# mLSTM decay hand-off between the Pool and Activation engines: counting of the argument semaphore and reuse of the decay buffers

A Trainium2 kernel in raw Bass, reviewed for correctness before it was run.

## The reference

~~~python
import jax
import jax.numpy as jnp
from jax import lax
import numpy as np
D_MODEL = 1024
BATCH = 1
SEQ = 512
DEPTH = 2
CTX_LEN = 256
GRID_W = 64
D_MIX = D_MODEL
ML_HEADS = 4
ML_DV = D_MIX // (2 * ML_HEADS)
ML_DK = ML_DV // 2
ML_CHUNK = 64
CONV_W = 5
NA_HEADS = 8
NA_DH = (D_MIX - ML_HEADS * ML_DV) // NA_HEADS
NA_WIN_H = 8
NA_WIN_W = 16
NA_QB = 16
NA_BAND_W = 2 * NA_WIN_W
ROPE_BASE = 10000.0
PEER_HEADS = 8
PEER_NKEYS = 128
PEER_EXPERTS = PEER_NKEYS * PEER_NKEYS
PEER_TOPK = 16
PEER_DKEY = 256
PEER_TB = 128
N_MOD = 6
ML_QK_W = 2 * ML_HEADS * ML_DK
ML_V_W = ML_HEADS * ML_DV
ML_G_W = 4 * ML_HEADS
NA_W = NA_HEADS * NA_DH
D_IN = ML_QK_W + 2 * ML_V_W + ML_G_W + 3 * NA_W
DEEPNORM_ALPHA = (2.0 * DEPTH) ** 0.25
DEEPNORM_BETA = (8.0 * DEPTH) ** -0.25
LN_EPS = 1e-5
kernel_name = 'hybrid_mlstm_natten_peer_dit'
def _layer_norm(x, w, b):
    xf = x.astype(jnp.float32)
    mu = xf.mean(-1, keepdims=True)
    var = jnp.square(xf - mu).mean(-1, keepdims=True)
    return ((xf - mu) * lax.rsqrt(var + LN_EPS) * w + b).astype(x.dtype)
def _modulation(cond, w, b):
    return jnp.split(jax.nn.silu(cond) @ w + b, N_MOD, axis=-1)
def _heads(t, h):
    return t.reshape(t.shape[0], t.shape[1], h, -1).transpose(0, 2, 1, 3)
def _merge_heads(t):
    return t.transpose(0, 2, 1, 3).reshape(t.shape[0], t.shape[2], -1)
def _split_in(p):
    sizes = (ML_QK_W, ML_V_W, ML_V_W, ML_G_W, NA_W, NA_W, NA_W)
    offs = [0]
    for s in sizes:
        offs.append(offs[-1] + s)
    return [p[..., a:b] for a, b in zip(offs[:-1], offs[1:])]
def _centred_dwconv(x, w):
    return lax.conv_general_dilated(
        x, w[:, None, :].astype(x.dtype), window_strides=(1,),
        padding=[(CONV_W // 2, CONV_W // 2)],
        dimension_numbers=('NWC', 'WIO', 'NWC'), feature_group_count=x.shape[-1])
def _axial_rope(t):
    T, d = t.shape[2], t.shape[-1]
    pos = jnp.arange(T)
    n_freq = d // 4
    inv = ROPE_BASE ** (-jnp.arange(n_freq, dtype=jnp.float32) / n_freq)
    ang = jnp.concatenate([(pos // GRID_W)[:, None] * inv, (pos % GRID_W)[:, None] * inv], -1)
    cos, sin = jnp.cos(ang), jnp.sin(ang)
    t1, t2 = t[..., : d // 2], t[..., d // 2:]
    return jnp.concatenate([t1 * cos - t2 * sin, t1 * sin + t2 * cos], -1).astype(t.dtype)
def _chunked(t):
    return t.reshape(t.shape[:2] + (t.shape[2] // ML_CHUNK, ML_CHUNK) + t.shape[3:])
def _mlstm_states(k, v, log_i, log_f, state):
    kc, vc = _chunked(k), _chunked(v)
    li, lf = _chunked(log_i), _chunked(log_f)
    b = jnp.cumsum(lf, axis=-1)
    b_last = b[..., -1]
    a = b_last[..., None] - b + li
    m_loc = a.max(-1)
    w = jnp.exp(a - m_loc[..., None])
    c_loc = jnp.einsum('bhcs,bhcsv,bhcsk->bhcvk', w, vc, kc)
    n_loc = jnp.einsum('bhcs,bhcsk->bhck', w, kc)
    def step(carry, xs):
        C, n, m = carry
        C_l, n_l, m_l, bl = xs
        m_new = jnp.maximum(bl + m, m_l)
        s_old = jnp.exp(bl + m - m_new)
        s_loc = jnp.exp(m_l - m_new)
        C_new = s_old[..., None, None] * C + s_loc[..., None, None] * C_l
        n_new = s_old[..., None] * n + s_loc[..., None] * n_l
        return (C_new, n_new, m_new), (C, n, m)
    front = lambda t: jnp.moveaxis(t, 2, 0)
    final, (c_in, n_in, m_in) = lax.scan(step, state, (front(c_loc), front(n_loc), front(m_loc), front(b_last)))
    back = lambda t: jnp.moveaxis(t, 0, 2)
    return (back(c_in), back(n_in), back(m_in)), final
def _mlstm_outputs(q, k, v, log_i, log_f, incoming):
    c_in, n_in, m_in = incoming
    qc, kc, vc = _chunked(q), _chunked(k), _chunked(v)
    li, lf = _chunked(log_i), _chunked(log_f)
    b = jnp.cumsum(lf, axis=-1)
    dmat = b[..., :, None] - b[..., None, :] + li[..., None, :]
    lower = jnp.tril(jnp.ones((ML_CHUNK, ML_CHUNK), bool))
    dmat = jnp.where(lower, dmat, -jnp.inf)
    m_inter = b + m_in[..., None]
    m_j = jnp.maximum(m_inter, dmat.max(-1))
    s = jnp.einsum('bhcjk,bhcsk->bhcjs', qc, kc) * jnp.exp(dmat - m_j[..., None])
    inter = jnp.exp(m_inter - m_j)
    num = jnp.einsum('bhcjs,bhcsv->bhcjv', s, vc) + inter[..., None] * jnp.einsum('bhcvk,bhcjk->bhcjv', c_in, qc)
    den = s.sum(-1) + inter * jnp.einsum('bhck,bhcjk->bhcj', n_in, qc)
    h = num / jnp.maximum(jnp.abs(den), jnp.exp(-m_j))[..., None]
    return h.reshape(h.shape[:2] + (-1, h.shape[-1]))
def _mlstm_bidir(qx, kx, vx, gx, qc, kc, vc, gc, need_ctx):
    B_ = qx.shape[0]
    f32 = jnp.float32
    zero = (jnp.zeros((B_, ML_HEADS, ML_DV, ML_DK), f32), jnp.zeros((B_, ML_HEADS, ML_DK), f32),
            jnp.zeros((B_, ML_HEADS), f32))
    hx, hc = [], []
    for d in range(2):
        o = (lambda t: t) if d == 0 else (lambda t: jnp.flip(t, axis=2))
        li_c, lf_c = o(gc[2 * d]), o(jax.nn.log_sigmoid(gc[2 * d + 1]))
        li_x, lf_x = o(gx[2 * d]), o(jax.nn.log_sigmoid(gx[2 * d + 1]))
        inc_c, final_c = _mlstm_states(o(kc), o(vc), li_c, lf_c, zero)
        inc_x, _ = _mlstm_states(o(kx), o(vx), li_x, lf_x, final_c)
        hx.append(o(_mlstm_outputs(o(qx), o(kx), o(vx), li_x, lf_x, inc_x)))
        if need_ctx:
            hc.append(o(_mlstm_outputs(o(qc), o(kc), o(vc), li_c, lf_c, inc_c)))
    return hx[0] + hx[1], (hc[0] + hc[1] if need_ctx else None)
def _head_norm(h, w):
    mu = h.mean(-1, keepdims=True)
    var = jnp.square(h - mu).mean(-1, keepdims=True)
    return _merge_heads((h - mu) * lax.rsqrt(var + LN_EPS)) * w
def _neighbourhood_attention(qx, kx, vx, qc, kc, vc, rpb, need_ctx):
    B_, T, _ = qx.shape
    rows = T // GRID_W
    kh = min(NA_WIN_H, rows)
    scale = NA_DH ** -0.5
    grid = lambda t: t.reshape(B_, rows, GRID_W, NA_HEADS, NA_DH).transpose(0, 3, 1, 2, 4)
    qg, kg, vg = grid(qx * scale), grid(kx), grid(vx)
    qh_c, kh_c, vh_c = _heads(qc * scale, NA_HEADS), _heads(kc, NA_HEADS), _heads(vc, NA_HEADS)
    n_cb = GRID_W // NA_QB
    q_cols = np.arange(GRID_W).reshape(n_cb, NA_QB)
    band_cols = np.clip(q_cols[:, :1] - NA_WIN_W // 2, 0, GRID_W - NA_BAND_W) + np.arange(NA_BAND_W)
    win_lo = np.clip(q_cols - NA_WIN_W // 2, 0, GRID_W - NA_WIN_W)[..., None]
    col_ok = (band_cols[:, None, :] >= win_lo) & (band_cols[:, None, :] < win_lo + NA_WIN_W)
    col_idx = np.clip(band_cols[:, None, :] - q_cols[..., None], 1 - NA_WIN_W, NA_WIN_W - 1) + NA_WIN_W - 1
    n_loc = kh * NA_BAND_W
    def row_block(r):
        r0 = jnp.clip(r - kh // 2, 0, rows - kh)
        k_band = lax.dynamic_slice_in_dim(kg, r0, kh, axis=2)[:, :, :, band_cols]
        v_band = lax.dynamic_slice_in_dim(vg, r0, kh, axis=2)[:, :, :, band_cols]
        q_blk = lax.dynamic_index_in_dim(qg, r, axis=2, keepdims=False).reshape(B_, NA_HEADS, n_cb, NA_QB, NA_DH)
        row_idx = r0 + jnp.arange(kh) - r + NA_WIN_H - 1
        bias = rpb[:, row_idx[None, None, :, None], col_idx[:, :, None, :]]
        s_loc = jnp.einsum('bhcqd,bhicjd->bhcqij', q_blk, k_band).astype(jnp.float32) + bias
        s_loc = jnp.where(col_ok[:, :, None, :], s_loc, -jnp.inf)
        s_ctx = jnp.einsum('bhcqd,bhnd->bhcqn', q_blk, kh_c).astype(jnp.float32)
        p = jax.nn.softmax(jnp.concatenate([s_loc.reshape(s_loc.shape[:4] + (n_loc,)), s_ctx], -1), axis=-1)
        p = p.astype(vx.dtype)
        out = (jnp.einsum('bhcqij,bhicjd->bhcqd', p[..., :n_loc].reshape(s_loc.shape), v_band)
               + jnp.einsum('bhcqn,bhnd->bhcqd', p[..., n_loc:], vh_c))
        return out.reshape(B_, NA_HEADS, GRID_W, NA_DH)
    out = lax.map(row_block, jnp.arange(rows))
    yx = out.transpose(1, 0, 3, 2, 4).reshape(B_, T, NA_W)
    yc = None
    if need_ctx:
        pc = jax.nn.softmax(jnp.einsum('bhnd,bhmd->bhnm', qh_c, kh_c).astype(jnp.float32), axis=-1)
        yc = _merge_heads(jnp.einsum('bhnm,bhmd->bhnd', pc.astype(vc.dtype), vh_c))
    return yx, yc
def _hybrid_mixer(ux, uc, w_in, b_gate, conv_w, ml_norm_w, rpb, w_out, need_ctx):
    f32 = jnp.float32
    px, pc = ux @ w_in, uc @ w_in
    def prep(p, rope):
        qk, v, o, g, nq, nk, nv = _split_in(p)
        qk = jax.nn.silu(_centred_dwconv(qk, conv_w)).astype(f32)
        q = _heads(qk[..., : ML_QK_W // 2], ML_HEADS)
        k = _heads(qk[..., ML_QK_W // 2:], ML_HEADS) * ML_DK ** -0.5
        if rope:
            q, k = _axial_rope(q), _axial_rope(k)
        gates = (g.astype(f32) + b_gate).reshape(g.shape[:2] + (4, ML_HEADS)).transpose(2, 0, 3, 1)
        return q, k, _heads(v.astype(f32), ML_HEADS), o, gates, nq, nk, nv
    qx, kx, vx, ox, gx, nqx, nkx, nvx = prep(px, True)
    qc, kc, vc, oc, gc, nqc, nkc, nvc = prep(pc, False)
    hx, hc = _mlstm_bidir(qx, kx, vx, gx, qc, kc, vc, gc, need_ctx)
    ml_x = (_head_norm(hx, ml_norm_w) * jax.nn.sigmoid(ox.astype(f32))).astype(ux.dtype)
    na_x, na_c = _neighbourhood_attention(nqx, nkx, nvx, nqc, nkc, nvc, rpb, need_ctx)
    yx = jnp.concatenate([ml_x, na_x], -1) @ w_out
    yc = None
    if need_ctx:
        ml_c = (_head_norm(hc, ml_norm_w) * jax.nn.sigmoid(oc.astype(f32))).astype(uc.dtype)
        yc = jnp.concatenate([ml_c, na_c], -1) @ w_out
    return yx, yc
def _peer(u, wq, sub_keys, up, down):
    B_, T, D = u.shape
    def block(ub):
        tb = ub.shape[0]
        q = (ub @ wq).reshape(tb, PEER_HEADS, 2, PEER_DKEY // 2)
        s1 = jnp.einsum('thd,hnd->thn', q[:, :, 0], sub_keys[:, 0])
        s2 = jnp.einsum('thd,hnd->thn', q[:, :, 1], sub_keys[:, 1])
        t1, i1 = lax.top_k(s1, PEER_TOPK)
        t2, i2 = lax.top_k(s2, PEER_TOPK)
        cand = (t1[..., :, None] + t2[..., None, :]).reshape(tb, PEER_HEADS, PEER_TOPK * PEER_TOPK)
        cidx = (i1[..., :, None] * PEER_NKEYS + i2[..., None, :]).reshape(tb, PEER_HEADS, PEER_TOPK * PEER_TOPK)
        top, pos = lax.top_k(cand, PEER_TOPK)
        eidx = jnp.take_along_axis(cidx, pos, -1).reshape(tb, PEER_HEADS * PEER_TOPK)
        g = jax.nn.softmax(top.astype(jnp.float32), axis=-1).reshape(tb, -1).astype(ub.dtype)
        act = jax.nn.gelu(jnp.einsum('td,tkd->tk', ub, up[eidx]))
        return jnp.einsum('tk,tkd->td', g * act, down[eidx])
    y = lax.map(block, u.reshape(B_ * T // PEER_TB, PEER_TB, D))
    return y.reshape(B_, T, D)
def setup_inputs(seed: int = 0) -> dict:
    key = jax.random.key(seed)
    ks = jax.random.split(key, 20)
    f32 = jnp.float32
    def nrm(k, shape, scale):
        return scale * jax.random.normal(k, shape, f32)
    L = DEPTH
    gate_base = jnp.repeat(jnp.array([0.0, 3.0, 0.0, 3.0], f32), ML_HEADS)
    return {
        'x': nrm(ks[0], (BATCH, SEQ, D_MODEL), 1.0),
        'c': nrm(ks[1], (BATCH, D_MODEL), 1.0),
        'ctx': nrm(ks[2], (BATCH, CTX_LEN, D_MODEL), 1.0),
        'c_ctx': nrm(ks[3], (D_MODEL,), 1.0),
        'ada_w': nrm(ks[4], (L, D_MODEL, N_MOD * D_MODEL), D_MODEL ** -0.5),
        'ada_b': nrm(ks[5], (L, N_MOD * D_MODEL), 0.02),
        'w_in': nrm(ks[6], (L, D_MODEL, D_IN), D_MODEL ** -0.5),
        'b_gate': gate_base + nrm(ks[7], (L, ML_G_W), 0.1),
        'conv_w': nrm(ks[8], (L, CONV_W, ML_QK_W), CONV_W ** -0.5),
        'ml_norm_w': 1.0 + nrm(ks[9], (L, ML_V_W), 0.1),
        'na_rpb': nrm(ks[10], (L, NA_HEADS, 2 * NA_WIN_H - 1, 2 * NA_WIN_W - 1), 0.1),
        'w_out': nrm(ks[11], (L, D_MIX, D_MODEL), DEEPNORM_BETA * D_MIX ** -0.5),
        'ln1_w': 1.0 + nrm(ks[12], (L, D_MODEL), 0.1),
        'ln1_b': nrm(ks[13], (L, D_MODEL), 0.02),
        'peer_wq': nrm(ks[14], (L, D_MODEL, PEER_HEADS * PEER_DKEY), D_MODEL ** -0.5),
        'peer_keys': nrm(ks[15], (L, PEER_HEADS, 2, PEER_NKEYS, PEER_DKEY // 2), (PEER_DKEY // 2) ** -0.5),
        'peer_up': nrm(ks[16], (L, PEER_EXPERTS, D_MODEL), D_MODEL ** -0.5),
        'peer_down': nrm(ks[17], (L, PEER_EXPERTS, D_MODEL), DEEPNORM_BETA),
        'ln2_w': 1.0 + nrm(ks[18], (L, D_MODEL), 0.1),
        'ln2_b': nrm(ks[19], (L, D_MODEL), 0.02),
    }
def reference(x, c, ctx, c_ctx, ada_w, ada_b, w_in, b_gate, conv_w, ml_norm_w, na_rpb, w_out,
              ln1_w, ln1_b, peer_wq, peer_keys, peer_up, peer_down, ln2_w, ln2_b):
    for l in range(DEPTH):
        need_ctx = l < DEPTH - 1
        sh1, sc1, g1, sh2, sc2, g2 = _modulation(c[:, None, :], ada_w[l], ada_b[l])
        csh1, csc1, cg1, csh2, csc2, cg2 = _modulation(c_ctx[None, None, :], ada_w[l], ada_b[l])
        ux = x * (1.0 + sc1) + sh1
        uc = ctx * (1.0 + csc1) + csh1
        yx, yc = _hybrid_mixer(ux, uc, w_in[l], b_gate[l], conv_w[l], ml_norm_w[l], na_rpb[l], w_out[l], need_ctx)
        x = _layer_norm(DEEPNORM_ALPHA * x + g1 * yx, ln1_w[l], ln1_b[l])
        fx = _peer(x * (1.0 + sc2) + sh2, peer_wq[l], peer_keys[l], peer_up[l], peer_down[l])
        x = _layer_norm(DEEPNORM_ALPHA * x + g2 * fx, ln2_w[l], ln2_b[l])
        if need_ctx:
            ctx = _layer_norm(DEEPNORM_ALPHA * ctx + cg1 * yc, ln1_w[l], ln1_b[l])
            fc = _peer(ctx * (1.0 + csc2) + csh2, peer_wq[l], peer_keys[l], peer_up[l], peer_down[l])
            ctx = _layer_norm(DEEPNORM_ALPHA * ctx + cg2 * fc, ln2_w[l], ln2_b[l])
    return x
_drawn_inputs = setup_inputs
def setup_inputs(seed=0):
    import zlib
    import numpy as np
    out = dict(_drawn_inputs(seed))
    spreads = {}
    factors = {'na_rpb': 4.967}
    for name, (base, spread) in spreads.items():
        noise = np.random.default_rng([zlib.crc32(name.encode()), seed]).standard_normal(out[name].shape)
        drawn = base * np.exp(spread * noise) if base else spread * noise
        out[name] = jnp.asarray(drawn.astype(out[name].dtype))
    for name, factor in factors.items():
        out[name] = (out[name] * factor).astype(out[name].dtype)
    return out
~~~

## The kernel before

This version failed with a semaphore race:

~~~text
SemaphoreRace: Pool (I-20590) increments semaphore 204:mixer.arg_ready from 12 to 13 and is not ordered after Activation (I-15888)'s wait for it >= 10, which can be met by Pool (I-20583) (incremented it to 10) and also by this update: on hardware the wait may pass after either.
~~~

Parts that the change does not touch are left out, as marked.

~~~python
import itertools
from contextlib import ExitStack
import numpy as np
import concourse.bass as bass
from concourse import mybir
F32 = mybir.dt.float32
U32 = mybir.dt.uint32
BF16 = mybir.dt.bfloat16
ALU = mybir.AluOpType
ACT = mybir.ActivationFunctionType
AX = mybir.AxisListType
P = 128
D = 1024
KD = D // P
L = 2
CTX, SEQ = 256, 512
NT, NCT = (CTX + SEQ) // P, CTX // P
T = CTX + SEQ
GRID_W = 64
ROWS = SEQ // GRID_W
MLH, DV, DK = 4, 128, 64
NAH, DH = 8, 64
QB, BAND, WIN = 16, 32, 16
NBAND = GRID_W // QB
BAND_LO = [min(max(b * QB - WIN // 2, 0), GRID_W - BAND) for b in range(NBAND)]
LOC = ROWS * BAND
N_MOD = 6
SH1, SC1, G1, SH2, SC2, G2 = range(N_MOD)
D_IN = 3088
COL_ML, COL_V, COL_O, COL_G, COL_NQ, COL_NK, COL_NV = 0, 512, 1024, 1536, 1552, 2064, 2576
PH, NKEY, TOPK = 8, 128, 16
NEXP = NKEY * NKEY
ALPHA = (2.0 * L) ** 0.25
EPS = 1e-5
LOWEST = -3.0e38
MASKED = -1.0e30
RING = 8
EARLY = 2
EXP_AT, NORM_AT = 11, 14
OPEN_EXP_AT, OPEN_NORM_AT, OPEN_LAST_NORM_AT = 9, 11, 2
LEAD = 2
ADA_GROUP = 4 * 512
ADA_GROUPS = L * N_MOD * D // ADA_GROUP
ADA_PER_LAYER = ADA_GROUPS // L
ADA_FIRST_JOB = 17
ADA_STRIDE = KD + 1
# ... lines 47 to 55 left out
C_ID, C_ROT, C_TRI, C_IOTA, C_KEEP, C_MASK, C_COS, C_SIN, C_END = 0, 128, 256, 512, 528, 528, 1552, 2064, 2576
def shape_constants():
# ... lines 58 to 68 left out
    for b in range(NBAND):
# ... lines 70 to 73 left out
        c[:, C_MASK + b * LOC:C_MASK + (b + 1) * LOC] = np.tile(np.where(ok, 0.0, MASKED), (1, ROWS))
# ... lines 75 to 127 left out
SECTIONS = (COL_NQ, COL_NK, COL_O, COL_NV, COL_V, COL_ML)
BANDS_SECTION = SECTIONS.index(COL_NV)
SLICES = 4
PIECES = 4
CTX_AT = NT - NCT
SCORE_PLAN = {(CTX_AT - 1, 5): ((0,), 5, 13), (CTX_AT - 1, 6): ((1, 2), 0, 16), (CTX_AT - 1, 7): ((3, 4), 0, 16),
              (CTX_AT, 0): ((5, 6, 7), 0, 14), (CTX_AT, 1): ((8, 9, 10), 2, 16), (CTX_AT, 2): ((11, 12, 13), 0, 16),
              (CTX_AT, 3): ((14, 15), 0, 8)}
SCORE_SLOTS = 5
LAST_TURN_AT = 14
TURN_X = (CTX_AT, 3, 8)
FIRST_AHEAD = (CTX_AT, 4, 2)
AHEAD_TWO = (5, 12)
SECTION_GAP = 2
# ... lines 142 to 169 left out
ACCUMULATORS = ((0, 1), (6, 7))
# ... lines 171 to 174 left out
OFF_F = [sum(6 - m for m in range(i)) * P for i in range(6)]
OFF_B = [0, 5 * P, 11 * P, 12 * P, 14 * P, 17 * P]
N_BLK = 21 * P
# ... lines 178 to 185 left out
SETTLE_AT = ((10, 12, 14), (10, 12), (10, 11, 13))
MODULATE_AT = (11, 14)
MODULATE_EARLY = (1, 3)
SQRT_AT = 14
TURN_UNIT, TURN_AT, TURNED_AT = 4, 6, 13
KEY_AT = 5
DIAGS = 4
FOLDS = 4 * PH
FOLD_AT = (1, 3, 5, 7)
FOLD_EVAC_AT = (3, 5, 7, 9)
LATE_KEY_AT = 11
def attention_pairs(l):
    return [(b, c) for b in range(NBAND + (NCT if l < L - 1 else 0)) for c in range(NAH // 2)]
JOB_SLOTS = 4
OUT_BANK = (6, 7)
# ... lines 201 to 216 left out
BAND_DMAS = NBAND * (P // BAND)
# ... lines 218 to 235 left out
def build(nc, xin, cT, consts, ada_w, ada_b, w_in, wg, bg, convw, ml_norm_w, bias, w_out, ln1, wqT, keysT,
          updown, ln2, mod_d, negm_d, out):
    with ExitStack() as ctx:
        def sb(name, shape, dt=F32):
            return ctx.enter_context(nc.sbuf_tensor(name, shape, dt))
        X = sb("X", [P, NT, D])
        CN = sb("CN", [P, C_KEEP])
# ... lines 243 to 248 left out
        ARENA_W = 46176
# ... lines 250 to 351 left out
        H = r(NT, 512)
# ... lines 353 to 393 left out
        VML_SCORES = -(-(sigo_at - ahead_scores_at) // (2 * NKEY))
# ... lines 395 to 444 left out
        WO_SLOTS, MIX_SLOTS = KD * D // (2 * D), KD * T // (2 * D)
# ... lines 446 to 448 left out
        psum = ctx.enter_context(nc.psum_tensor("psum", [P, 8, 512], F32))
        ps = [psum[:, i, :] for i in range(8)]
        sems = {}
        def sem(name):
            if name not in sems:
                sems[name] = ctx.enter_context(nc.semaphore(name))
# ... lines 455 to 474 left out
        STORED_GROUPS = [n for n in range(1, ADA_GROUPS) if n % ADA_PER_LAYER]
        @block.sync
        def _(e):
# ... lines 478 to 487 left out
            for l in range(L):
# ... lines 489 to 560 left out
                for n in range(2 * NBAND):
                    if n == 2:
                        e.wait_ge(sem("mixer.num_ready"), MLH * (NT - (0 if l < L - 1 else NCT)))
                        e.dma_start(wo[:], w_out[l].rearrange("(k p) n -> p k n", p=P)).then_inc(sem("experts.wo_loaded"), 16)
                    if n >= 2:
# ... lines 566 to 601 left out
        def _(e):
# ... lines 603 to 628 left out
            for l in range(L):
# ... lines 630 to 716 left out
                def head_sums(h, j):
# ... lines 718 to 723 left out
                    for d, src, at in ((0, list(range(j + 1)), at_f), (1, b_sources(j), at_b)):
                        for i in src:
                            mm = e.matmul(bank[:, d * (DV + 1):(d + 1) * (DV + 1)], WD2[h % 2][:, d, at(i, j):at(i, j) + P],
                                          vml[:, i, h, :], start=(i == src[0]), stop=(i == src[-1]))
                    mm.then_inc(sem("mixer.num_ready"), 1)
                pairs, items = attention_pairs(l), turn_items(l)
                def scores(p):
# ... lines 731 to 891 left out
                        e.wait_ge(sem(f"ahead.slice_loaded{j % SLICES}"), 16 * (j // SLICES + 1))
                    if x == 0 and k == 0:
                        if a < 2:
                            e.wait_ge(sem("ahead.score_kept"), 2 * PH - 1 + a)
                        else:
                            e.wait_ge(sem("ahead.u_kept"), KD - 3 + a)
                    if x == 0 and a == 0:
                        e.wait_ge(sem("ahead.u_kept"), k + 1)
                    if x >= 1 and k == 0:
                        e.wait_ge(sem("ahead.kept"), PIECES * (x - 1) + a + 1)
                    bank, w = ps[2 + a][:], wslice[:, j % SLICES, :]
                    if SECTIONS[x] in (COL_V, COL_O, COL_NV):
                        mm = e.matmul(bank, uTx[:, k, a * P:(a + 1) * P], w, start=(k == 0), stop=(k == KD - 1), skip_group_check=True)
                    else:
                        mm = e.matmul(bank, w[:, a * P:(a + 1) * P], uTx[:, k, :], start=(k == 0), stop=(k == KD - 1), skip_group_check=True)
                    if a == PIECES - 1:
                        mm.then_inc(sem("ahead.slice_mm"), 1)
                def weigh_quarters(t, n, k, first, last):
                    e.wait_ge(sem("experts.diag_ready"), n + (k + 1))
                    for hf in range(2):
                        for i in range(2):
                            rows, o = slice(64 * i, 64 * i + 64), 64 * (i ^ hf)
                            mm = e.matmul(ps[ACCUMULATORS[t % 2][hf]][o:o + 64, :], diag[rows, k % DIAGS, rows],
                                          ring[k % RING][rows, D + hf * 512:D + (hf + 1) * 512], start=first, stop=last, skip_group_check=True)
                    mm.then_inc(sem("experts.slot_done"), 1)
                def ahead_unit(t, h):
                    un = t * PH + h
                    for k in range(TOPK):
                        if (t, h, k) == (CTX_AT, 0, LAST_TURN_AT):
                            turn_u(CTX_AT + 1)
                        for n, kk in scores_in_slot(t, h, k):
                            ahead_score(n, kk)
                        if (t, h) == TURN_X[0:2] and 0 <= k - TURN_X[2] < KD:
                            turn_x(k - TURN_X[2])
                        for x, y, a in ahead_at.get(slot_number(t, h, k), ()):
                            section_mm(x, y, a)
                        (weigh_quarters if t >= CTX_AT else weigh)(t, un * TOPK, k, h == 0 and k == 0, h == PH - 1 and k == TOPK - 1)
                def folding_unit(h, turn=None):
                    for k in range(TOPK):
                        if k == TURN_AT and turn is not None:
                            turn_u(turn)
                        if k in FOLD_AT:
                            fold(h + LEAD + 1, FOLD_AT.index(k))
                        if k == LATE_KEY_AT:
                            e.wait_ge(sem("experts.wk_evac"), 4 * (h + LEAD + 2))
                            e.wait_ge(sem("experts.route_read"), h + LEAD + 2)
                            key_scores(h + LEAD + 1, ps[2])
                        if h or k >= EARLY:
                            weigh(0, h * TOPK, k)
                def tile(t, more):
                    if t >= 2:
                        e.wait_ge(sem("experts.acc_free"), t)
                    last = PH - 1
                    if q_ctx and t >= CTX_AT:
                        for h in range(PH):
                            ahead_unit(t, h)
                        return
                    if t == 0:
                        for h in range(PH - LEAD - 1):
                            folding_unit(h, t + 1 if h == TURN_UNIT else None)
                    else:
                        unit(t, 0, LEAD + 1)
                        with e.Fori(1, TURN_UNIT) as h:
                            unit(t, h, h + LEAD + 1)
                        unit(t, TURN_UNIT, TURN_UNIT + LEAD + 1, t + 1 if more else None)
                    if more:
                        e.wait_ge(sem("experts.uT_ready"), t + 2)
                        e.sem_inc(sem("pe_token"), 1)
                    if q_ctx and t == CTX_AT - 1:
                        for h in range(PH - LEAD - 1, PH):
                            ahead_unit(t, h)
                        return
                    with e.Fori(PH - LEAD - 1, last) as h:
                        unit(t, h, h + (LEAD + 1 - PH) if more else None)
                    unit(t, last, last + (LEAD + 1 - PH) if more else None)
                for t in range(nt):
                    tile(t, t + 1 < nt)
        @block.scalar
        def _(e):
            ch = Chain(e, sem("act_chain"))
            e.wait_ge(sem("c_loaded"), 16)
            e.wait_ge(sem("sT32_zero"), 1)
            e.activation(sT32[:, :, 0:2], sT[:], ACT.Silu).then_inc(sem("silu_c"), 1)
            meet(e, "act")
            for l in range(L):
                q_ctx = l < L - 1
                t0 = 0 if q_ctx else NCT
                jobs = proj_jobs(l)
                n_conv = [0]
                def silu(c):
                    e.wait_ge(sem("mixer.conv_done"), c + 1)
                    if l and c == 0:
                        e.wait_ge(sem("mixer.bands_placed"), 16 * BAND_DMAS)
                    if q_ctx and c >= 2:
                        e.wait_ge(sem("mixer.rope_done"), c - 1)
                    if q_ctx or c >= 2:
                        e.activation(mlqk[:, c, 0:CTX], cvs_of(l, c)[:, 0:CTX], ACT.Silu).then_inc(sem("mixer.silu_ctx"), 1)
                    e.activation(ysil_of(l, c), cvs_of(l, c)[:, 260:772], ACT.Silu).then_inc(sem("mixer.silu_done"), 1)
                gc = gcol.rearrange("p (a t r) -> p a t r", a=4, t=NT)
                def decays(h, i):
                    m = h * NT + i
                    if m == 0:
                        e.wait_ge(sem("mixer.proj_evac_v"), ordinals(jobs)[first_job(jobs, "X")])
                        e.wait_ge(sem("mixer.proj_mm"), last_job(jobs, before_mixing(l)))
                        e.wait_ge(sem("mixer.rope_done"), 4)
                    e.wait_ge(sem("mixer.arg_ready"), m + 1)
                    if i == 0:
                        e.wait_ge(sem(f"mixer.negm_loaded{h % 2}"), 32 * (h // 2 + 1))
                    nm, WD = negm[h], WD2[h % 2]
                    gf, gb = gc[:, 0, i, h:h + 1], gc[:, 1, i, 4 + h:5 + h]
                    if i >= t0:
                        for d, at, g in ((0, at_f(i, i), gf), (1, at_b(i, i), gb)):
                            e.activation(WD[:, d, at:at + P], WD[:, d, at:at + P], ACT.Exp, bias=g)
                    fs = max(i + 1, t0)
                    if fs < NT:
                        ins = e.activation(WD[:, 0, at_f(i, fs):at_f(i, fs) + (NT - fs) * P], nm[:, 0, fs * P:T], ACT.Exp, bias=gf)
                    n = SEQ if i < NCT else (i - NCT) * P
                    if n:
                        ins = e.activation(WD[:, 1, OFF_B[i]:OFF_B[i] + n], nm[:, 1, CTX:CTX + n], ACT.Exp, bias=gb)
                    if q_ctx and 0 < i < NCT:
                        ins = e.activation(WD[:, 1, OFF_B[i] + SEQ:OFF_B[i] + SEQ + i * P], nm[:, 1, 0:i * P], ACT.Exp, bias=gb)
                    ins.then_inc(sem("mixer.decay_ready"), 1)
                def gates_exp():
                    eF, eB = gate_lines[l][2:4]
                    e.wait_ge(sem("mixer.negm_ready"), 2)
                    ch.link(e.activation(eF, eF, ACT.Exp, scale=-1.0))
                    e.activation(eB, eB, ACT.Exp, scale=-1.0).then_inc(sem("mixer.gates_done"), 1)
                done = 0
                for n, (kind, i, part, ev) in enumerate(jobs):
                    if kind == "B":
                        decays(0, n - first_job(jobs, "B"))
                    if ev != "a":
                        continue
                    bank = ps[job_bank(jobs, l, n)]
                    width = SEQ if part == "x" else CTX
                    tc = slice(CTX, T) if part == "x" else slice(0, CTX)
                    if kind == "M" and part == "x" and i >= 2:
                        e.wait_ge(sem("mixer.conv_done"), i - 1)
                    if kind in "VO" and l == 0:
                        e.wait_ge(sem("mixer.rope_done"), 4)
                    e.wait_ge(sem("mixer.proj_mm"), n + 1)
                    if kind == "T":
                        cnd = 1 if part == "x" else 0
                        ins = e.activation(u_cols(l, i, tc.start, tc.stop), bank[:, 0:width], ACT.Identity, scale=mod_scalar(l, SC1, i, cnd),
                                           bias=mod_scalar(l, SH1, i, cnd))
                    elif kind == "G":
                        if i == 0 and part == "x":
                            e.wait_ge(sem("mixer.small_loaded"), 96)
                        piece = width // 4
                        for s in range(4):
                            ins = e.activation((li, lf)[i][:, tc.start + s * piece:tc.start + (s + 1) * piece], bank[32 * s:32 * s + 8, 0:piece], ACT.Identity, bias=bgs[32 * s:32 * s + 8, i:i + 1])
                    elif kind == "M":
                        at = 262 if part == "x" else 2
                        ins = e.activation(raw_of(l, i)[:, at:at + width], bank[:, 0:width], ACT.Copy)
                    elif kind == "Q":
                        if part == "x":
                            ins = e.activation(nq_grid(l, i),
                                               bank[:, :].rearrange("p (r b c) -> p r b c", r=ROWS, b=NBAND), ACT.Copy, scale=DH ** -0.5)
                        else:
                            ins = e.activation(nq[:, i, 0:CTX], bank[:, 0:CTX], ACT.Copy, scale=DH ** -0.5)
                    elif kind == "K":
                        ins = e.activation(nk[:, i, tc], bank[:, 0:width], ACT.Copy)
                    elif kind == "V":
                        ins = e.activation(vml[:, i, :, 0:DV], bank[:, :].rearrange("p (h d) -> p h d", h=MLH), ACT.Copy)
                    elif kind == "O":
                        ins = e.activation(sigo[:, i, :], bank[:], ACT.Sigmoid)
                    elif kind == "B":
                        if l == 0 and i == NCT - 1:
                            e.wait_ge(sem("mod_stored"), 64 * len(STORED_GROUPS))
                        ins = e.activation(vlat[:, i - NCT, :] if i >= NCT else vband[:, 2 * NBAND + i, :], bank[:], ACT.Copy)
                    ins.then_inc(sem("mixer.proj_evac_a"), 1)
                    done += 1
                    if kind == "G" and i == 1 and part == "c":
                        e.wait_ge(sem("mixer.proj_evac_a"), done)
                        ch.link(e.activation(lnl, lf, ACT.Abs))
                        ch.link(e.activation(lnl, lnl, ACT.Exp, scale=-1.0))
                        e.activation(lnl, lnl, ACT.Ln, bias=1.0).then_inc(sem("mixer.ln_done"), 1)
                        if l == 0:
                            gates_exp()
                    if l == 0 and kind == "M" and i >= 1 and part == "c":
                        silu(i - 1)
                        if i == 3:
                            silu(3)
                    if l and kind == "M" and i == 3:
                        silu(0)
                        silu(1)
                        gates_exp()
                    if l and kind == "K" and i == 1:
                        silu(2)
                    if l and kind == "K" and i == 2:
                        silu(3)
                    if l and kind == "K" and i == 3:
                        e.wait_ge(sem("ahead.kept"), PIECES * len(SECTIONS))
                        for t in range(NCT, NT):
                            e.activation(sigo[:, t, :], sigo[:, t, :], ACT.Sigmoid)
                for x in range(value_jobs(jobs), NT):
                    decays(0, x)
                meet(e, "act")
                for h in range(1, MLH):
                    for i in range(NT):
                        decays(h, i)
                pairs, items = attention_pairs(l), turn_items(l)
                e.wait_ge(sem("mixer.bands_placed"), 16 * BAND_DMAS)
                def first_key(n):
                    return 0 if pairs[n // 2][0] < NBAND else LOC
                def keep_probT(n):
                    e.wait_ge(sem("mixer.pT_mm"), n + 1)
                    if n >= JOB_SLOTS:
                        e.wait_ge(sem("mixer.o_mm"), n // 2 - 1)
                    bank, a0 = ps[4 + items.index(("job", n)) % 2], first_key(n)
                    e.activation(probT[n % JOB_SLOTS][:, a0:512], bank[:, a0:512], ACT.Copy).then_inc(sem("mixer.pT_ready"), 1)
# ... lines 1103 to 1214 left out
                            gate_exp(LEAD, 0)
                        if ahead:
                            beside(t, h, k)
                        if folded is not None and k in FOLD_EVAC_AT:
                            fold_out(folded, FOLD_EVAC_AT.index(k))
                        if k == EXP_AT and route:
                            gate_exp(un + LEAD, h)
                        if k == SQRT_AT and settled is not None:
                            root(settled)
                        if k == TURNED_AT and turned is not None:
                            keep_uT(turned)
                def tile(t, more):
                    first, last = t == 0, PH - 1
                    turned = t + 1 if more else None
                    if q_ctx and t >= CTX_AT:
                        for h in range(PH):
                            unit(t, h, more or h < PH - LEAD, (h - LEAD) % PH, t - 1 if h == 1 else None, ahead=True)
                    elif first:
                        opening_unit()
                        for h in range(1, PH - LEAD - 1):
                            unit(t, h, True, (h - LEAD) % PH, None, h + LEAD + 1, turned if h == TURN_UNIT else None)
                    else:
                        unit(t, 0, True, PH - LEAD)
                        unit(t, 1, True, PH - LEAD + 1, t - 1)
                        with e.Fori(2, TURN_UNIT) as h:
                            unit(t, h, True, h - LEAD)
                        unit(t, TURN_UNIT, True, TURN_UNIT - LEAD, turned=turned)
                    if q_ctx and t == CTX_AT - 1:
                        for h in range(PH - LEAD - 1, PH):
                            unit(t, h, True, h - LEAD, ahead=True)
                    elif not q_ctx or t < CTX_AT:
                        unit(t, PH - LEAD - 1, True, PH - 2 * LEAD - 1)
                        with e.Fori(PH - LEAD, last) as h:
                            unit(t, h, more, h - LEAD)
                        unit(t, last, more, last - LEAD)
                    if not first:
                        e.wait_ge(sem("experts.tile_done"), t)
                        e.sem_inc(sem("act_token"), 1)
                    e.wait_ge(sem("experts.slot_done"), (t + 1) * PH * TOPK)
                    e.sem_inc(sem("act_token"), 1)
                    sums = [ps[x] for x in ACCUMULATORS[t % 2]]
                    e.activation(ysb[:, 0:512], sums[0][:], ACT.Copy)
                    if q_ctx and t >= CTX_AT:
                        e.activation(ysb[0:64, 512:D], sums[1][64:P, :], ACT.Copy)
                        ins = e.activation(ysb[64:P, 512:D], sums[1][0:64, :], ACT.Copy)
                    else:
                        ins = e.activation(ysb[:, 512:D], sums[1][:], ACT.Copy)
                    ins.then_inc(sem("experts.acc_free"), 1)
                    if not more:
                        root(t)
                    if not more and q_ctx:
                        e.wait_ge(sem("experts.slot_done"), NT * PH * TOPK)
                        for a in range(PIECES):
                            keep_piece(len(SECTIONS) - 1, a)
                root_first(0)
                for q in range(4):
                    fold_out(0, q)
                e.wait_ge(sem("experts.uT_mm"), 1)
                for j in range(2):
                    ins = e.activation(uTs[:, 4 * j:4 * j + 4, :], ps[4 + j][:, :].rearrange("p (k n) -> p k n", k=4), ACT.Copy)
                ins.then_inc(sem("experts.uT_ready"), 1)
                for m in range(1, nt - 1):
                    root_first(m)
                gate_exp(0, PH - LEAD)
                for q in range(4):
                    fold_out(1, q)
                root_first(nt - 1)
                for k in range(EARLY):
                    slot(0, k, PH - LEAD)
                for q in range(4):
                    fold_out(LEAD, q)
                for t in range(nt):
                    tile(t, t + 1 < nt)
        @block.gpsimd
        def _(e):
            e.memset(epsc[:], EPS).then_inc(sem("eps_set"), 1)
            meet(e, "pool")
            for l in range(L):
                q_ctx = l < L - 1
                if l == 0:
                    for group in range(1, ADA_GROUPS):
                        al, i = group // ADA_PER_LAYER, group % ADA_PER_LAYER
                        if group >= 2:
                            e.wait_ge(sem("mod_row"), group)
                        for g in range(4):
                            e.dma_start(adab1[32 * g:32 * g + 32, :], bias_of[al, i, g:g + 1, :].to_broadcast([32, 512])).then_inc(sem("adab1_loaded"), 16)
                        for k in range(KD):
                            m = (group - 1) * KD + k
                            if m >= 2:
                                e.wait_ge(sem("adak_mm"), m - 1)
                            e.dma_start(adak[m % 2], ada_w[al, k * P:(k + 1) * P, i * ADA_GROUP:(i + 1) * ADA_GROUP]).then_inc(sem(f"adak_loaded{m % 2}"), 16)
                        if i:
                            e.wait_ge(sem("mod_row"), group + 1)
                            for g in range(4):
                                e.dma_start(mod_to[al, :, i, g, :], modrow1[32 * g:32 * g + 2, :]).then_inc(sem("mod_stored"), 16)
                    e.wait_ge(sem("mod_stored"), 64 * len(STORED_GROUPS))
                t0 = 0 if q_ctx else NCT
                nt = NT - t0
                jobs = proj_jobs(l)
                def args(h, i):
                    nm, WD = negm[h], WD2[h % 2]
                    if i >= t0:
                        for d, at, tri in ((0, at_f(i, i), C_TRI), (1, at_b(i, i), C_TRI + P)):
                            ins = e.tensor_tensor(WD[:, d, at:at + P], nm[:, d, i * P:(i + 1) * P], CN[:, tri:tri + P], ALU.add)
                        ins.then_inc(sem("mixer.arg_ready"), 1)
                    else:
                        e.sem_inc(sem("mixer.arg_ready"), 1)
                e.wait_ge(sem("mixer.proj_mm"), last_job(jobs, before_mixing(l)))
                e.wait_ge(sem("mixer.rope_done"), 4)
                e.wait_ge(sem("mixer.negm_loaded0"), 32)
                for x in range(NT):
                    args(0, x)
                meet(e, "pool")
                for h in range(1, MLH):
                    e.wait_ge(sem(f"mixer.negm_loaded{h % 2}"), 32 * (h // 2 + 1))
                    if h >= 2:
                        e.wait_ge(sem("mixer.num_ready"), (h - 1) * nt)
                    for x in range(NT):
                        args(h, x)
                e.wait_ge(sem("mixer.masks_loaded"), 16)
                for n in range(2 * NBAND):
                    e.wait_ge(sem(f"mixer.bias_loaded{n % 2}"), 16 * (n // 2 + 1))
                    for q in range(4):
                        ins = e.tensor_tensor(biasb[:, n % 2, q, :], biasb[:, n % 2, q, :], masks[:, n // 2, :], ALU.add)
                    ins.then_inc(sem("mixer.bias_ready"), 1)
                meet(e, "pool")
                def gather(k):
                    e.indirect_dma_start(ring[k % RING], None, updown,
                                         bass.IndirectOffsetOnAxis(ap=idx16[:, k:k + 1], axis=0)).then_inc(sem(f"rows{k % RING}"), 16)
                for k in range(TOPK):
                    if k % RING == 0:
                        e.wait_ge(sem("experts.idx_ready"), k // RING + 1)
                    if k < MIX_SLOTS:
                        turned = min(2 * (k + 1) - t0, nt)
                        if turned > 0:
                            e.wait_ge(sem("experts.y_ready"), turned)
                    if k == MIX_SLOTS:
                        e.wait_ge(sem("experts.y_ready"), nt)
                    if k == RING - 1:
                        e.wait_ge(sem("experts.ln1_done"), 1)
                    if k >= RING:
                        e.wait_ge(sem("experts.slot_done"), k + 1 - RING)
                    gather(k)
                with e.Fori(1, nt * PH) as un:
                    for k in range(TOPK):
                        if k % RING == 0:
                            e.wait_ge(sem("experts.idx_ready"), un * 2 + (k // RING + 1))
                            e.sem_inc(sem("pool_token"), 1)
                        e.wait_ge(sem("experts.slot_done"), un * TOPK + (k + 1 - RING))
                        e.sem_inc(sem("pool_token"), 1)
                        gather(k)
        @block.vector
        def _(e):
            ch = Chain(e, sem("dve_chain"))
            lc = Chain(e, sem("dve_loop_chain"), sem("dve_restarts"))
            e.memset(sT32[:], 0.0).then_inc(sem("sT32_zero"), 1)
            e.memset(one_sc1[0:64, :], 0.0)
            e.memset(one_sc1[64:P, :], 1.0)
            e.memset(one_sc2[0:64, :], 1.0)
            ch.link(e.memset(one_sc2[64:P, :], 0.0))
            def ada_row(group, dst, bias_row):
                i = group % ADA_PER_LAYER
                if SC1 // 2 == i or SC2 // 2 == i:
                    one = one_sc1 if SC1 // 2 == i else one_sc2
                    ins = e.scalar_tensor_tensor(out=dst, in0=ps[7][:], scalar=one[:, 0:1], in1=bias_row, op0=ALU.add, op1=ALU.add)
                else:
                    ins = e.tensor_tensor(dst, ps[7][:], bias_row, ALU.add)
                ins.then_inc(sem("mod_row"), 1)
            def ada_keep(l):
                e.wait_ge(sem("modcol_t"), l + 1)
                e.tensor_copy(modcol[:, l], ps[7][:].rearrange("p (cb g r) -> p g cb r", cb=4, g=4)[:, :, :, 0:2]).then_inc(sem("modcol_kept"), 1)
            e.wait_ge(sem("adab0_loaded"), 64)
            e.wait_ge(sem("mod_mm"), 1)
            ada_row(0, modrow0, adab0)
            ada_keep(0)
            meet(e, "dve")
            for l in range(L):
                q_ctx = l < L - 1
                t0 = 0 if q_ctx else NCT
                jobs = proj_jobs(l)
                for a in range(4 if l else 2):
                    for c0, c1 in ((0, 2), (258, 262), (774, 776)):
                        ins = e.memset(raw_of(l, a)[:, c0:c1], 0.0)
                ch.link(ins)
                evac_no = ordinals(jobs)
                def conv(c):
                    lo = 0 if (q_ctx or c >= 2) else 260
                    for part in "xc":
                        if ("M", c, part, "a") in jobs:
                            e.wait_ge(sem("mixer.proj_evac_a"), evac_no[jobs.index(("M", c, part, "a"))])
                    if c >= 2:
                        e.wait_ge(sem("mixer.silu_done"), c - 1)
                    if l:
                        e.wait_ge(sem("ahead.kept"), PIECES * len(SECTIONS))
                        e.wait_ge(sem("mixer.small_loaded"), 96)
                    cvb = cvs_of(l, c)[:, lo:772]
                    ch.link(e.tensor_scalar(cvb, raw_of(l, c)[:, lo:772], convs[:, c, 0:1], None, ALU.mult))
                    for w in range(1, 5):
                        ins = e.scalar_tensor_tensor(out=cvb, in0=raw_of(l, c)[:, lo + w:772 + w], scalar=convs[:, c, w:w + 1], in1=cvb, op0=ALU.mult, op1=ALU.add)
                        if w < 4:
                            ch.link(ins)
                    ins.then_inc(sem("mixer.conv_done"), 1)
                def gates():
                    gF, gB, eF, eB, nMf, nMb = gate_lines[l]
                    e.wait_ge(sem("mixer.ln_done"), 1)
                    ch.link(e.scalar_tensor_tensor(out=lf, in0=lf, scalar=0.0, in1=lnl, op0=ALU.min, op1=ALU.subtract))
                    ch.link(e.memset(lnl, 1.0))
                    for g, F, nM, back in ((gF, eF, nMf, False), (gB, eB, nMb, True)):
                        parts = [(0, CTX), (CTX, T)] if back else [(0, T)]
                        for what, src, dst in (("sum", lf, F), ("max", g, cum)):
                            if what == "max":
                                ch.link(e.tensor_tensor(g, li, F, ALU.subtract))
# ... lines 1427 to 1436 left out
                def apply(h, i):
# ... lines 1438 to 1440 left out
                    SX, SC = ps[m % 2], ps[2 + m % 2]
# ... lines 1442 to 1526 left out
                def head_rows(h, j):
                    m = h * (NT - t0) + j - t0
                    at = 4 + m % 4
                    e.wait_ge(sem("mixer.num_ready"), m + 2)
                    o = (2 * NT + j) * 8 + h
                    dn = psum[:, at:at + 2, DV:2 * DV + 2:DV + 1]
# ... lines 1533 to 1647 left out
                if True:
                    nt = NT - t0
                    UN = TOPK
                    u_before = 0 if l == 0 else PH * NT
                    def route(un, slot, bank=2):
                        if q_ctx and isinstance(un, int) and un >= CTX_AT * PH:
                            e.wait_ge(sem("ahead.score_kept"), un - CTX_AT * PH + 1)
                            e.sem_inc(sem("experts.dve_token"), 1)
                            S = [kept_score(un - CTX_AT * PH)[:, hf] for hf in range(2)]
                        else:
                            e.wait_ge(sem("experts.key_mm"), un + 1)
                            e.sem_inc(sem("experts.dve_token"), 1)
                            S = [ps[bank][:, hf * NKEY:(hf + 1) * NKEY] for hf in range(2)]
# ... lines 1661 to 1858 left out
def kernel(**inputs):
# ... lines 1860 to 1865 left out
    def inp(name, a):
        a = _np.ascontiguousarray(a)
        arrays[f"in_{name}"] = a
        return nc.dram_tensor(f"in_{name}", a.shape, _mybir.dt.from_np(a.dtype), kind="ExternalInput").ap()
# ... lines 1870 to 1881 left out
    args = [
# ... lines 1883 to 1897 left out
        nc.dram_tensor("mod_rows", (L, 2, N_MOD * D), _mybir.dt.float32).ap(),
        nc.dram_tensor("negm_rows", (L, 2, MLH, T), _mybir.dt.float32).ap(),
        nc.dram_tensor("out_0", (1, SEQ, D), _mybir.dt.float32, kind="ExternalOutput").ap(),
# ... lines 1901 to 1905 left out
~~~

## The change

Only real diagonal additions on Pool should advance `mixer.arg_ready`, so the sequencer-side `sem_inc` for skipped context blocks of the last layer is dropped. Activation then counts `NT - t0` arguments per head and waits only for blocks with `i >= t0`. Skipped blocks used to inherit Pool's guard on reuse of `WD2[h % 2]`, so Activation now takes that guard itself with a wait on `mixer.num_ready` at the start of heads 2 and 3.

~~~diff
--- before.py
+++ after.py
@@ -993,9 +993,12 @@
                     if m == 0:
                         e.wait_ge(sem("mixer.proj_evac_v"), ordinals(jobs)[first_job(jobs, "X")])
                         e.wait_ge(sem("mixer.proj_mm"), last_job(jobs, before_mixing(l)))
                         e.wait_ge(sem("mixer.rope_done"), 4)
-                    e.wait_ge(sem("mixer.arg_ready"), m + 1)
+                    if i >= t0:
+                        e.wait_ge(sem("mixer.arg_ready"), h * (NT - t0) + i - t0 + 1)
+                    if i == 0 and h >= 2:
+                        e.wait_ge(sem("mixer.num_ready"), (h - 1) * (NT - t0))
                     if i == 0:
                         e.wait_ge(sem(f"mixer.negm_loaded{h % 2}"), 32 * (h // 2 + 1))
                     nm, WD = negm[h], WD2[h % 2]
                     gf, gb = gc[:, 0, i, h:h + 1], gc[:, 1, i, 4 + h:5 + h]
@@ -1316,10 +1319,8 @@
                     if i >= t0:
                         for d, at, tri in ((0, at_f(i, i), C_TRI), (1, at_b(i, i), C_TRI + P)):
                             ins = e.tensor_tensor(WD[:, d, at:at + P], nm[:, d, i * P:(i + 1) * P], CN[:, tri:tri + P], ALU.add)
                         ins.then_inc(sem("mixer.arg_ready"), 1)
-                    else:
-                        e.sem_inc(sem("mixer.arg_ready"), 1)
                 e.wait_ge(sem("mixer.proj_mm"), last_job(jobs, before_mixing(l)))
                 e.wait_ge(sem("mixer.rope_done"), 4)
                 e.wait_ge(sem("mixer.negm_loaded0"), 32)
                 for x in range(NT):
~~~

## The check

The check is the build for the chip, then a run in the instruction-level simulator with its race detector on. The run must end, and the outputs must be finite and agree with the reference within bounds. The ways it can end:

A. it passes
B. a data race: two accesses to the same memory (SBUF, PSUM or DRAM) that nothing orders, a PSUM bank conflict among them
C. a semaphore race: a wait that different increments can meet, or an increment or clear that is not ordered with a wait and can change what the wait sees
D. deadlock or hang: instructions wait on each other for ever, whether the build finds the cycle, the simulator stops, or the run times out
E. NaN or inf turns up in an output or on the way
F. wrong values: finite, but they differ from the reference by more than the check allows
G. a read of memory that was never written or still holds another tile's data, or an access out of bounds
H. the build refuses the kernel: no space, an operand or instruction that the hardware rules do not allow, or a check of the builder such as low-precision accumulation
I. the chip stops the program with an error

## The review, before the run

**The race being repaired.** In layer 1, `t0 = 2`. The old `args` issued a bare `e.sem_inc` for blocks 0 and 1 of each head. Update 12→13 is head 2, block 0. Pool's sequencer can perform it while head 1's `tensor_tensor` work is still running. The Trainium skill (PSUM page) says a sequencer-only instruction waits for earlier work to be dispatched, not completed. That increment could therefore stand in for the tenth.

After the change, every increment of `mixer.arg_ready` is `ins.then_inc(...)` on a Pool `tensor_tensor`. Layer 0 already used that form throughout, with 24 increments, and the reported race lies in layer 1. One increasing stream of increments attached to one engine's `tensor_tensor` work leaves a single increment able to meet each wait.

**Counts, `mixer.arg_ready`.**
- Layer 0: `h*6 + i + 1` equals the old `m + 1`. Total 24 on both sides.
- Layer 1: Pool makes 4 increments per head, and the wait is `h*4 + i - 2 + 1`. Head 0 waits 1..4, head 1 5..8, head 2 9..12, head 3 13..16. Pool's total is 16.
- `m` restarts each layer as before, so the existing reset between layers is relied on unchanged. No other wait on this semaphore is visible.

**WAR on `WD2[h % 2]`.** PE reads head h-2 and Activation overwrites it for head h. Blocks 0 and 1 of layer 1 used to be ordered by Pool's `num_ready` wait followed by `sem_inc`. They now have `e.wait_ge(sem("mixer.num_ready"), (h - 1) * (NT - t0))`.
- PE increments once per `head_sums(h, j)`, on the last matmul, giving `NT - t0` per head. DVE's `m = h * (NT - t0) + j - t0` agrees.
- Head 2 waits for 4 (head 0 finished) and head 3 for 8 (heads 0 and 1 finished). The wait precedes every write of the head, so block 1 is covered too.
- Heads 0 and 1 use the two buffers for the first time in a layer. Head 0 has the `m == 0` waits on `proj_mm` and `rope_done`, which match Pool's own. Head 1 comes after `meet(e, "act")`.

**Activation against Pool inside one buffer.** Pool writes only diagonals.
- Layer 1 forward diagonals sit at 11P, 15P, 18P and 20P. Skipped blocks write 2P..6P and 7P..11P, taking `at_f` as row offset plus distance.
- Backward `OFF_B` gives 0..4P and 5P..9P for blocks 0 and 1. The latent diagonals fall at 11P, 13P, 16P and 20P.
- These are disjoint, so running ahead of Pool does no harm. For `i >= t0` the in-place Exp still waits for its own addition.

**`negm` reads.** Activation keeps its own `negm_loaded{h % 2}` wait at `i == 0`, before any use of `nm`. It never needed Pool for that.

**Deadlock.** Activation at head 2 needs PE to finish head 0, and Activation issued head 0's decays long before. The old path had the same dependency through Pool, so no new cycle appears. In layer 0 the added wait is already implied by `arg_ready`.

**Consumers.** `decay_ready` still rises once per block, six per head. For skipped blocks `ins` is bound, since `fs = 2 < 6` and `n = 512`. The removed `else` leaves `args` empty for those blocks. Shapes, dtypes and numerics do not change.

**Least trusted place.** Blocks 0 and 1 of layer 1 no longer place Pool's wait on `negm_loaded1 >= 32` before Activation's first `decay_ready` of head 1. If Sync releases head 3's load on that first decay, its increment is unordered with Pool's wait. If it waits for the whole head, blocks 2..5 restore the order. Sync's guard for that load is not shown. The old run also stopped at head 2 of layer 1, so everything after that point is unproven in this version.

Chances: A 0.71, B 0.07, C 0.11, D 0.03, E 0.01, F 0.04, G 0.01, H 0.01, I 0.01.

Forecast: A

## The result

The version passed the check. It also gave the right result on a Trainium2 chip.

## Why

**What the earlier run decides.** The failing version reported a Pool update of `mixer.arg_ready` from 12 to 13 that could meet Activation's wait for 10. Under the old count `m + 1`, the wait for 10 is head 1, block 3, and the update to 13 belongs to head 2, block 0. In layer 1 `t0 = 2`, so that update was the bare `e.sem_inc(sem("mixer.arg_ready"), 1)`.

Before it, Pool waited for `negm_loaded0 >= 64` and for `num_ready >= (h - 1) * nt = 4`, which means head 0 was finished. Neither is a wait for Pool's own head 1 additions. By the Trainium skill's PSUM page, a sequencer-only instruction waits for earlier work to be dispatched, not completed. With the count at 9, the bare increment could therefore be the one that made it 10.

The message does not name the layer, but its instruction ids fit layer 1. If each call takes one id, the seven ids after I-20583 up to I-20590 are the four additions of blocks 4 and 5, the two waits before head 2 and the bare increment. In layer 0 the increment sits on the second addition after those waits, which would be I-20591. Besides, layer 0 never took the `else` branch and its Pool code is unchanged, so a layer 0 race would very likely have been reported again.

**Why the new semaphore count holds.** Every remaining increment in the printed lines is `ins.then_inc(sem("mixer.arg_ready"), 1)` on a Pool `tensor_tensor`. Layer 1 has 4 per head and 16 in all. The wait `h * (NT - t0) + i - t0 + 1` runs 1..4, 5..8, 9..12 and 13..16. Layer 0 keeps 24 and 24. Keeping `m + 1` under `if i >= t0` would have asked for 17 at head 2, block 4, a value that Pool's 16 increments never reach. Activation would have hung there at the latest (not run).

**Why buffer reuse holds.** The increments for skipped blocks had carried a second meaning. Pool reached head 2 only after its `num_ready` wait, so Activation's wait for block 0 of head 2 also meant that PE had finished reading `WD2[0]` for head 0.

Activation now waits itself: `e.wait_ge(sem("mixer.num_ready"), (h - 1) * (NT - t0))`. In layer 1 that is 4 before head 2 and 8 before head 3. PE increments once per `head_sums`. Sync's wait for `MLH * (NT - (0 if l < L - 1 else NCT))`, 16 in layer 1, agrees with 4 per head.

Dropping this line would have let blocks 0 and 1 of head 2 overwrite `WD2[0]` with no wait in the printed lines to hold them behind head 0's matmuls: by reading, a data race, unless Sync's omitted guard on the head 2 `negm` load supplies that order (not run).

**Why running ahead of Pool is harmless.** The definitions of `at_f` and `at_b` are omitted; they are taken here as positions inside the rows that `OFF_F` and `OFF_B` start. For skipped blocks of layer 1, Activation then writes forward columns 2P..6P and 7P..11P and backward columns 0..4P and 5P..9P. The diagonals that Pool writes start at 11P or later in both directions. For `i >= t0`, the in-place Exp still waits for its own addition.

**Loads of `negm`.** Activation waits for `negm_loaded{h % 2}` at `i == 0`, before it reads `nm`, so this read never depended on Pool's increment.

**Not settled.** The two halves of the change were not run apart, so the need for the added wait rests on reading. How `mixer.arg_ready` returns to zero between layers, and what releases the later `negm` loads, are among the omitted lines. The pass shows only that no fault was found there.

## On a chip

This version gave the right result on a Trainium2 chip, so for that run nothing is open. A wait that two increments can meet depends on timing, and one good chip run shows one timing; the case for safety rests on the code, where each printed `mixer.arg_ready` increment is attached to a Pool addition and Activation waits for `num_ready` itself, on the skill page about sequencer increments, and on the race detector's clean run.

## The review in hindsight

The forecast was right. The deciding step was to read the removed `else` as two things: an increment with the wrong completion meaning, and a carrier of Pool's guard on `WD2`. The review closed the first with "every increment of `mixer.arg_ready` is `ins.then_inc(...)`" and the 4-per-head count. It closed the second with the new `num_ready` wait of 4 and 8, and it checked with column numbers that Activation could run ahead of Pool.

The place it trusted least, Sync's release of the head 3 `negm` load, raised no report. That doubt was reasonable, since removing a wait can also remove an ordering that a third engine relied on.

One right step was stated without its evidence: "the reported race lies in layer 1". The tool message names no layer, but the distance from I-20583 to I-20590 already fitted the bare increment of layer 1, if each call takes one id. The pass supports it too, because the unchanged Pool code of layer 0 raised no report.

## What to carry to other kernels

A bare semaphore increment from a sequencer that shares a counter with increments attached to engine work can overtake them and meet an earlier wait, so check what orders it behind their completion. When such an increment is removed, recount every wait on that semaphore for each layer or trip. Then ask what else the removed wait ordered, such as reuse of a buffer guarded on the incrementing engine, and give the waiting engine that guard directly.
